# A change to a kernel

A Trainium2 kernel in raw Bass. Each change is traced through the code before it is run; then its result is given, and at the end why.

## The inputs

From the reference program:

~~~python
D_MODEL = 1024
BATCH = 1
SEQ = 512
DEPTH = 1
DEC_BATCH = 8
DEC_SEQ = 8
PAST_LEN = 2048
PAGE_SIZE = 128
HEAD_DIM = 64
D_ATTN = D_MODEL // 2
N_HEADS = D_ATTN // HEAD_DIM
N_KV_HEADS = N_HEADS // 4
GQA_GROUP = N_HEADS // N_KV_HEADS
KV_DIM = N_KV_HEADS * HEAD_DIM
N_BRANCH = 3
CMP_LEN = 32
CMP_STRIDE = 16
CMP_HIDDEN = HEAD_DIM
SEL_BLOCK = 64
N_SEL = 16
WINDOW = 512
ROT_DIM = HEAD_DIM // 4
ROPE_THETA = 500000.0
D_CONV = D_MODEL - D_ATTN
CONV_W = 3
D_MIX = D_ATTN + D_CONV
D_FF = ((8 * D_MODEL + 3 * 256 - 1) // (3 * 256)) * 256
N_IN = D_ATTN + 2 * N_BRANCH * KV_DIM + N_BRANCH * N_HEADS + 3 * D_CONV
Q_BLOCK = 64
EPS = 1e-6
NEG_INF = -1e30
SEL_BONUS = 1e3
kernel_name = 'hymba_nsa_shortconv_adaln_step'
~~~

The reference program's inputs, by name, type and shape:

~~~text
x_prompt: float32 [1, 512, 1024]
x_sample: float32 [8, 8, 1024]
cache_k_cmp: float32 [1, 160, 128, 2, 64]
cache_v_cmp: float32 [1, 160, 128, 2, 64]
cache_k_slc: float32 [1, 160, 128, 2, 64]
cache_v_slc: float32 [1, 160, 128, 2, 64]
state_k_win: float32 [1, 8, 512, 2, 64]
state_v_win: float32 [1, 8, 512, 2, 64]
state_conv: float32 [1, 8, 2, 512]
page_table: int32 [8, 16]
c_prompt: float32 [1, 1024]
c_sample: float32 [8, 1024]
w_ada: float32 [1, 1024, 6144]
b_ada: float32 [1, 6144]
ln1_g: float32 [1, 1024]
w_in: float32 [1, 1024, 2840]
q_norm_g: float32 [1, 64]
k_norm_g: float32 [1, 3, 64]
pe_cmp: float32 [1, 32, 64]
w_ck1: float32 [1, 2048, 64]
w_ck2: float32 [1, 64, 64]
w_cv1: float32 [1, 2048, 64]
w_cv2: float32 [1, 64, 64]
w_conv: float32 [1, 3, 512]
attn_out_g: float32 [1, 512]
conv_out_g: float32 [1, 512]
w_o: float32 [1, 1024, 1024]
ln2_g: float32 [1, 1024]
w_gu: float32 [1, 1024, 5632]
w_down: float32 [1, 2816, 1024]
~~~

## The kernel

This version passes the check below. Parts that the changes do not touch are left out, as marked.

~~~python
from contextlib import ExitStack
import concourse.bass as bass
import numpy as np
from concourse import mybir
ALU = mybir.AluOpType
ACT = mybir.ActivationFunctionType
AX = mybir.AxisListType.X
F32 = mybir.dt.float32
F32R = mybir.dt.float32r
I32 = mybir.dt.int32
U32 = mybir.dt.uint32
D = 1024
SEQ, NB, NQ = 512, 8, 8
TS = NB * NQ
TOK = SEQ + TS
HALF = TOK // 2
HD, NH, NKV, G = 64, 8, 2, 4
KV = NKV * HD
PAST = 2048
CH = PAST // 16
NC = CH - 1
PCH = SEQ // 16
PNC = PCH - 1
NF = 2816
NFT = NF // 128
# ... lines 26 to 29 left out
QS = HD ** -0.5
WR = 4
CR = 4
TM = [128, 128, 128, 128, TS]
TQ, TKC, TVC, TKS, TVS, TKW, TVW, TG, TEND = 0, 512, 640, 768, 896, 1024, 1152, 1280, 1304
C_ID, C_ROPE, C_ROPEC, C_CAUS, C_CMB, C_CM01, C_NEW, C_WIN, C_OVL, C_TRI, C_SEL, C_ONE, C_P8, C_END = np.cumsum(
# ... lines 36 to 39 left out
ADA_STEPS = 10
# ... lines 41 to 59 left out
    for gp in range(4):
# ... lines 61 to 73 left out
def plan_banks():
    ring, wide, low_ring, extra = [], [], [], []
# ... lines 76 to 86 left out
    for u in range(19):
        if u < 17:
            ring += [("xt", u + 1, i) for i in range(4)]
        if u < 18:
# ... lines 91 to 108 stand in the diff
        low_ring += [("pcS", t, 0), ("pcS", t, 1), ("pcPT", t, 0), ("pcPT", t, 1)]
        wide.append(("pO", t, 0))
        for br in range(2):
            wide.append(("pO", t, 1 + br))
# ... lines 113 to 118 left out
    before = len(ring)
# ... lines 120 to 150 left out
def decoder_kernel(nc, a, o):
# ... lines 152 to 154 left out
    with ExitStack() as ctx:
# ... lines 156 to 162 left out
        def sem(name):
            return ctx.enter_context(nc.semaphore(name))
        bank = [ctx.enter_context(nc.psum_tensor(f"bank{i}", [128, 512], F32)) for i in range(8)]
        bank_filled = [sem(f"bank_filled{i}") for i in range(8)]
        bank_free = [sem(f"bank_free{i}") for i in range(8)]
        cst = sb("cst", C_END)
# ... lines 169 to 171 left out
        kTc = hbuf[:, 0:2048].rearrange("p (b s n) -> p b s n", b=2, s=2)
        pT = hbuf[:, 2048:4096].rearrange("p (s n) -> p s n", s=16)
# ... lines 174 to 186 left out
        late = arena[:, CR * 2048:NFT * TOK]
        hcT = late[:, 0:4 * TOK].rearrange("p (f n) -> p f n", f=4)
        yrs = late[:, 4 * TOK:5 * TOK]
        modss = late[0:9, 0:2048]
# ... lines 191 to 199 stand in the diff
        osm = late[0:TS, 0:1536].rearrange("p (h c n) -> p h c n", h=8, c=3)
        otmp = late[:, 1536:2048]
        ulr = late[0:18, 3800:4312]
# ... lines 203 to 208 stand in the diff
        mem = sb("mem", 4 * TOK + 2048 + 7168)
        vTt = mem[:, 0:4 * TOK]
# ... lines 211 to 214 left out
        qTp = att[:, 0:2048].rearrange("p (g n) -> p g n", g=4)
        gbc = att[:, 5120:7168].rearrange("p (s n) -> p s n", s=2)
        qblk = att[:, 2048:2560]
        kTp = att[:, 2560:3584].rearrange("p (x n) -> p x n", x=2)
        kTn = att[:, 3584:3712].rearrange("p (x n) -> p x n", x=2)
        kcm = att[:, 3712:4864].rearrange("p (b n) -> p b n", b=9)
# ... lines 221 to 226 left out
        wnd = winb.rearrange("p (x b n) -> p x b n", x=2, b=2)
# ... lines 228 to 235 left out
        gat = sb("gat", 120)
        gate = gat[:, :].rearrange("p (t h c) -> p t h c", t=5, h=8)
        small = sb("small", 256)
        selb = sb("selb", 512)
# ... lines 240 to 261 left out
        consts_loaded, gains_loaded, c_loaded, comp_w_loaded, bias_loaded, conv_state_loaded, pages_loaded = (
            sem(n) for n in ("consts_loaded", "gains_loaded", "c_loaded", "comp_w_loaded", "bias_loaded",
                             "conv_state_loaded", "pages_loaded"))
        x_loaded = [sem(f"x_loaded{t}") for t in range(5)]
        w_loaded = [sem(f"w_loaded{i}") for i in range(WR)]
        cache_loaded = [sem(f"cache_loaded{i}") for i in range(CR)]
        win_loaded, xin_loaded, rows_back, rows_out, stored, kvc_stored = (
            sem(n) for n in ("win_loaded", "xin_loaded", "rows_back", "rows_out", "stored", "kvc_stored"))
        dve_step, act_step = sem("dve_step"), sem("act_step")
        (cleared, scrow_ready, x_square, x_root, xn_ready, idx_ready, hT_ready, u_end_ready, y_ready, y_square, y_inv,
         vT_ready, v_scaled, half_ready, pre_ready, silu_ready, nrm_square, nrm_root, nrm_done, gate_exp, gates_ready,
         c_exp, c_prob, c_group, sel_ready, s_min, s_exp, o_row, p_in, p_exp, p_prob, p_soft, attn_ready, a_square,
         a_root, a_ready, x1_ready, x1_square, x1_root, x1n_ready, dn_read, out_ready, hi_ready, lo_ready,
         h_low, h_high, h_low2) = (sem(n) for n in (
# ... lines 276 to 279 left out
        def ps(key):
            return bank[at[key][0]]
        def want_free(eng, key):
            b, n = at[key]
            if n:
                eng.wait_ge(bank_free[b], n)
        def want_filled(eng, key):
            b, n = at[key]
            eng.wait_ge(bank_filled[b], n + 1)
        def want_emptied(eng, key):
            b, n = at[key]
            eng.wait_ge(bank_free[b], n + 1)
        def fills(ins, key):
            ins.then_inc(bank_filled[at[key][0]], 1)
        def frees(ins, key):
            ins.then_inc(bank_free[at[key][0]], 1)
# ... lines 296 to 303 left out
        for gp in range(4):
            caches += [("cache_k_slc", 2 * gp + b, ("T", gp, 3, b)) for b in range(2)]
            caches += [("cache_v_slc", 2 * gp + b, ("O", gp, 0)) for b in range(2)]
        def cache(eng, i):
            eng.wait_ge(cache_loaded[i % CR], 16 * (i // CR + 1))
            return cring[:, i % CR, :].rearrange("p (s n) -> p s n", s=16)
# ... lines 310 to 349 left out
        def _(sp):
            for t in range(5):
                sp.dma_start(xs[0:TM[t], t, :], tok_rows("x_prompt", "x_sample", t)).then_inc(x_loaded[t], 16)
            for dst, c0, w in ((modss[:, 0:2048], 0, 2048), (modss2, 3 * D, 2048),
                               (grow[:, 0:D], 2 * D, D), (grow[:, D:2 * D], 5 * D, D)):
                sp.dma_start(dst, a["b_ada"][0:1, c0:c0 + w].to_broadcast([9, w])).then_inc(bias_loaded, 16)
            def load(i):
# ... lines 357 to 365 left out
                dst, k0, nk, w = wch[:, i % WR], 512 * kh, 4, 512
                if kind == "gu":
                    for x in range(2):
                        c0 = x * NF + 256 * n
# ... lines 370 to 373 left out
                src, c0 = a[{"ada": "w_ada", "in": "w_in", "cv": "w_in", "wo": "w_o", "dn": "w_down"}[kind]], 512 * n
                if kind == "in":
                    w = min(512, TEND - c0)
                if kind == "cv":
                    c0 = TEND + 512 * (0, 2, 1)[n]
# ... lines 379 to 387 left out
            def store(dst, src):
                sp.dma_start(dst, src).then_inc(stored, 16)
# ... lines 390 to 392 left out
            for c0, name in ((TKC, "p_k_cmp"), (TVC, "p_v_cmp")):
                sp.dma_start(out_rows(name), pj[:, 0:4, c0:c0 + 128]).then_inc(kvc_stored, 16)
# ... lines 395 to 406 left out
            sp.wait_ge(nrm_done, 6)
# ... lines 408 to 419 left out
            for gp in range(4):
                sp.wait_ge(o_row, gp + 1)
                sp.dma_start(o_rows[2 * gp:2 * gp + 2].rearrange("b h q n -> (b h q) n"),
                             orows[:, 192 * gp:192 * gp + 192]).then_inc(rows_out, 16)
            sp.wait_ge(rows_out, 64)
            for b in range(NB):
                sp.dma_start(late[NQ * b:NQ * b + NQ, 0:1536].rearrange("q (h n) -> q h n", h=8),
                             o_rows[b].rearrange("h q n -> q h n")).then_inc(rows_back, 16)
            want_filled(sp, ("O", 3, 1))
            for t in range(5):
                sp.dma_start(xin[0:TM[t], t, :], tok_rows("x_prompt", "x_sample", t)).then_inc(xin_loaded, 16)
            for i in range(done + WR, len(chunks)):
                load(i)
            for n in range(2):
                for t in range(5):
                    sp.wait_ge(out_ready, 5 * n + t + 1)
                    dst = o["y_prompt"][0, 128 * t:128 * t + 128, :] if t < 4 else o["y_sample"].rearrange("b q d -> (b q) d")
                    count += store(dst[:, 512 * n:512 * n + 512], xs[0:TM[t], t, 512 * n:512 * n + 512])
            sp.wait_ge(kvc_stored, 32)
            sp.wait_ge(stored, 16 * count)
        @block.gpsimd
        def _(pool):
            for b in range(NB):
                pt = a["page_table"]
                pool.dma_start(pti[:, b:b + 1], bass.AP(pt.tensor, 16 * b, [[1, 16], [0, 8], [1, 1]])).then_inc(pages_loaded, 16)
            pool.wait_ge(idx_ready, 1)
            loaded = 0
            def window(gp):
                for x, w in enumerate("kv"):
                    if gp:
                        want_filled(pool, ("O", gp - 1, 1))
                    for b in range(2):
                        pool.dma_start(wnd[:, x, b, :], a[f"state_{w}_win"][0, 2 * gp + b].rearrange("(c s) k d -> c (s k d)", s=4)
                                       ).then_inc(win_loaded, 16)
            for i, (name, b, last) in enumerate(caches):
                if i >= CR:
                    want_filled(pool, caches[i - CR][2])
                slot = cring[:, i % CR, :]
                if b is None:
                    pool.wait_ge(kvc_stored, 32)
                    pool.dma_start(slot[0:PCH, :], o[name].rearrange("l b (c s) k d -> (l b c) (s k d)", s=16)
                                   ).then_inc(cache_loaded[i % CR], 16)
                else:
                    pool.indirect_dma_start(slot, None, a[name].rearrange("l n (c s) k d -> (l n c) (s k d)", s=16),
                                            bass.IndirectOffsetOnAxis(idx[:, b:b + 1], 0)).then_inc(cache_loaded[i % CR], 16)
                if i == 18:
                    window(0)
                if i >= 22 and (i - 22) % 4 == 0:
                    window((i - 18) // 4)
            for t in range(4):
                pool.wait_ge(h_high, t + 1)
                cols = slice(128 * t, 128 * t + 128)
                for k0, n, z, zl in hlo_at[1:]:
                    ins = low(pool, zl[:, :, cols], z[:, :, cols], hhi[:, k0:k0 + n, cols])
                ins.then_inc(h_low2, 1)
        def spread_chunks(copy, u, i, n):
# ... lines 476 to 481 left out
        def _(act):
            steps = [0]
            def link(ins):
                steps[0] += 1
                ins.then_inc(act_step, 1)
                act.wait_ge(act_step, steps[0])
            act.dma_start(cst[:, :], a["consts"]).then_inc(consts_loaded, 16)
# ... lines 489 to 496 left out
            act.dma_start(gains[:, 0:64], a["q_norm_g"].to_broadcast([128, 64])).then_inc(gains_loaded, 16)
# ... lines 498 to 522 left out
            for n in range(3):
# ... lines 524 to 526 left out
                for t in range(5):
                    want_filled(act, ("in", n, t))
                    dst, src = pj[0:TM[t], t, 512 * n:512 * n + w], ps(("in", n, t))[0:TM[t], 0:w]
                    if n == 0:
                        dst = dst.rearrange("p (g k d) -> p g k d", g=4, k=2)
                        src = src.rearrange("p (k g d) -> p g k d", k=2, g=4)
# ... lines 533 to 546 left out
            def nrm(i):
                act.wait_ge(nrm_square, i + 1)
                P, n = NORMS[i][1], NORMS[i][2]
                act.activation(small[0:P, 64:64 + n], small[0:P, 32:32 + n], ACT.Sqrt, bias=epst[0:P, 0:1], scale=1.0 / HD
                               ).then_inc(nrm_root, 1)
# ... lines 552 to 558 left out
            for u in range(18):
# ... lines 560 to 567 left out
                act.copy(half[:, :, 0:m], ps(("pre", u))[64:128, 0:2 * n].rearrange("p (k c) -> p k c", k=2)[:, :, 1:n]
                         ).then_inc(half_ready, 1)
                want_emptied(act, ("pre", u))
                if u:
# ... lines 572 to 579 stand in the diff
                want_filled(act, ("kct", i))
# ... lines 581 to 619 stand in the diff
                for hh in range(2):
                    want_filled(act, ("pcPT", t, hh))
                    frees(act.copy(ppTc[:, 4 * hh:4 * hh + 4, :],
                                   ps(("pcPT", t, hh))[0:PNC, :].rearrange("p (h n) -> p h n", h=4)), ("pcPT", t, hh))
                for br in range(2):
                    for i in range(NH + 1):
                        if i < NH:
                            want_emptied(act, ("pS", t, br, i))
                            w = 128 * (t + 1)
                            c0 = 128 + 8 * br + i
                            act.activation(psb[:, i % 2, 0:w], psb[:, i % 2, 0:w], ACT.Exp, bias=small[:, 144 + i:145 + i],
                                           scale=-1.0, accum_out=small[:, c0:c0 + 1]).then_inc(p_soft, 1)
# ... lines 632 to 707 left out
        def _(dve):
            steps = [0]
            def link(ins):
                steps[0] += 1
                ins.then_inc(dve_step, 1)
                dve.wait_ge(dve_step, steps[0])
# ... lines 714 to 716 left out
            dve.memset(qblk, 0.0).then_inc(cleared, 1)
# ... lines 718 to 722 left out
            def evac(key, dst, src):
                want_filled(dve, key)
                frees(dve.tensor_copy(dst, src), key)
# ... lines 726 to 752 left out
            for n in range(ADA_FIRST):
                ada_rows(n)
                if n == 3:
# ... lines 756 to 763 left out
                    for k in range(8):
                        dve.tensor_scalar(hT[:, k, 0:SEQ], hT[:, k, 0:SEQ], mod[:, 0, 0, k, 0:1], mod[:, 0, 1, k, 0:1],
                                          ALU.mult, ALU.add).then_inc(hT_ready, 1)
# ... lines 767 to 813 left out
            def norm_rope(i):
                name, P, n, t0, nt, nh, gain = NORMS[i]
                if name == "kcm":
                    for b in range(t0, t0 + nt):
                        want_emptied(dve, ("cmp", 2 * b))
                    v = kcm[0:P, t0:t0 + nt, :]
                else:
                    for t in range(t0, t0 + nt):
                        want_emptied(dve, ("in", {"q": 0, "ks": 1, "kw": 2}[name], t))
                    c0 = {"q": TQ, "ks": TKS, "kw": TKW}[name]
                    v = pj[0:P, t0:t0 + nt, c0:c0 + 64 * nh]
                v = v.rearrange("p t (h d) -> p t h d", h=nh)
                q = sqb[0:P, 0:64 * n].rearrange("p (t h d) -> p t h d", t=nt, h=nh)
                link(dve.tensor_tensor(q, v, v, ALU.mult))
                dve.tensor_reduce(small[0:P, 32:32 + n], q, AX, ALU.add).then_inc(nrm_square, 1)
                dve.wait_ge(nrm_root, i + 1)
                link(dve.reciprocal(small[0:P, 32:32 + n], small[0:P, 64:64 + n]))
                rs = small[0:P, 32:32 + n].rearrange("p (t h) -> p t h", t=nt).unsqueeze(3).to_broadcast([P, nt, nh, 64])
                link(dve.tensor_tensor(v, v, rs, ALU.mult))
                gn = gains[0:P, 64 * gain:64 * gain + 64].unsqueeze(1).unsqueeze(1).to_broadcast([P, nt, nh, 64])
                link(dve.tensor_tensor(v, v, gn, ALU.mult))
                if name == "kcm":
                    cs = cst[0:P, C_ROPEC:C_ROPEC + 16].unsqueeze(1).to_broadcast([P, nt, 16])
                else:
                    cs = cst[0:P, C_ROPE + 16 * t0:C_ROPE + 16 * (t0 + nt)].rearrange("p (t c) -> p t c", t=nt)
                cos, sin = (cs[:, :, x:x + 8].unsqueeze(2).to_broadcast([P, nt, nh, 8]) for x in (0, 8))
                x1, x2 = v[:, :, :, 0:8], v[:, :, :, 8:16]
                r = [ropb[0:P, 256 * j:256 * j + 8 * n].rearrange("p (t h d) -> p t h d", t=nt, h=nh) for j in range(4)]
                dve.tensor_tensor(r[0], x1, cos, ALU.mult)
                dve.tensor_tensor(r[1], x2, sin, ALU.mult)
                dve.tensor_tensor(r[2], x2, cos, ALU.mult)
                link(dve.tensor_tensor(r[3], x1, sin, ALU.mult))
                dve.tensor_tensor(x1, r[0], r[1], ALU.subtract)
                dve.tensor_tensor(x2, r[2], r[3], ALU.add).then_inc(nrm_done, 1)
                dve.wait_ge(nrm_done, i + 1)
# ... lines 849 to 858 left out
            for u in range(18):
# ... lines 860 to 868 left out
                frees(dve.tensor_tensor(half[:, :, 0:m], half[:, :, 0:m],
                                        ps(("pre", u))[0:64, 0:2 * n].rearrange("p (k c) -> p k c", k=2)[:, :, 0:m], ALU.add),
# ... lines 871 to 882 stand in the diff
                want_filled(dve, key)
                for k in range(2):
                    r = slice(64 * k, 64 * k + 64)
# ... lines 886 to 905 stand in the diff
                vj = imps[:, :].unsqueeze(2).to_broadcast([128, NC1, NC1])
                r1, r2 = (z.rearrange("p (j i) -> p j i", j=NC1) for z in (rk1, rk2))
                dve.tensor_tensor(r1, vi, vj, ALU.is_gt)
                link(dve.tensor_tensor(r2, vi, vj, ALU.is_equal))
                link(dve.tensor_tensor(rk2, rk2, cst[:, C_TRI:C_TRI + 900], ALU.mult))
                link(dve.tensor_tensor(rk1, rk1, rk2, ALU.add))
                link(dve.tensor_reduce(sel32[:, 1:31], r1, AX, ALU.add))
# ... lines 913 to 954 stand in the diff
                    key = ("O", gp, x)
# ... lines 956 to 964 left out
            for t in range(4):
# ... lines 966 to 988 left out
                def add_branch(x):
# ... lines 990 to 1003 left out
                    if x == 2:
                        dve.tensor_tensor(ov, ov, ot, ALU.add).then_inc(attn_ready, 1)
# ... lines 1006 to 1022 left out
            dve.wait_ge(rows_back, 128)
            ov = pj[0:TS, 4, 0:512].rearrange("p (h d) -> p h d", h=8)
            ot = otmp[0:TS, :].rearrange("p (h d) -> p h d", h=8)
            for x in range(3):
# ... lines 1027 to 1030 left out
                if x == 2:
                    dve.tensor_tensor(ov, ov, ot, ALU.add).then_inc(attn_ready, 1)
# ... lines 1033 to 1061 left out
            dve.wait_ge(stored, 16 * N_STORED)
            dve.wait_ge(kvc_stored, 32)
            dve.wait_ge(xin_loaded, 80)
            for n in range(2):
                cols = slice(512 * n, 512 * n + 512)
                for t in range(6):
                    if n and t:
                        second_norm(t - 1)
                    if t < 5:
# ... lines 1071 to 1076 left out
                        dve.tensor_tensor(xs[0:P, t, cols], x1t[0:P, i % 2, :], xin[0:P, t, cols], ALU.add).then_inc(x1_ready, 1)
# ... lines 1078 to 1118 left out
            for n in range(2):
                cols = slice(512 * n, 512 * n + 512)
                for t in range(5):
# ... lines 1122 to 1127 left out
                    dve.tensor_tensor(xs[0:P, t, cols], yt[0:P, i % 2, :], xs[0:P, t, cols], ALU.add).then_inc(out_ready, 1)
# ... lines 1129 to 1132 left out
        def _(pe):
            def turn(dst, src):
                P = src.shape[0]
                return pe.transpose(dst, src, ident[0:P, 0:P])
# ... lines 1137 to 1188 left out
            for n in range(3):
                w = min(512, TEND - 512 * n)
                for t in range(5):
                    key = ("in", n, t)
                    want_free(pe, key)
                    for kh in range(2):
                        wt = weights(pe, ("in", n, kh))
                        for k in range(4):
                            kk = 4 * kh + k
                            if n == 0 and t == 0:
                                pe.wait_ge(hT_ready, kk + 1)
# ... lines 1200 to 1235 left out
            for u in range(19):
# ... lines 1237 to 1247 left out
                if u:
                    key, m, x = ("cmp", u - 1), (NC if u <= 16 else PNC), (u - 1) % 2
                    want_free(pe, key)
                    pe.wait_ge(silu_ready, u)
                    for k in range(2):
# ... lines 1253 to 1267 stand in the diff
                    want_free(pe, key)
                    for t in (range(4), (4,))[s]:
                        c0 = 128 * (t % 4)
# ... lines 1271 to 1273 left out
            for x, c in enumerate((TKS, TKW)):
                key = ("kT", x)
                want_free(pe, key)
                for t in range(4):
                    ins = turn(ps(key)[:, 128 * t:128 * t + 128], pj[:, t, c:c + 128])
                fills(ins, key)
            want_free(pe, ("kTn",))
# ... lines 1281 to 1291 stand in the diff
                    bb = 2 * gp + b
# ... lines 1293 to 1302 stand in the diff
                fills(pe.matmul(ps(key)[:, 0:32], cpx, cst[0:NC, C_OVL:C_OVL + 32],
                                start=True, stop=True), key)
                key = ("cO", gp)
                want_free(pe, key)
                want_emptied(pe, ("cPT", gp))
                for b in range(2):
# ... lines 1309 to 1342 stand in the diff
                    bb = 2 * gp + b
# ... lines 1344 to 1349 stand in the diff
                    pe.wait_ge(s_exp, 2 * gp + (1 if i < 4 else 2))
                    if i < 5:
                        src = wsb[:, 0:512] if i == 4 else ssb[:, 512 * i:512 * i + 512]
                        for s in range(4):
                            ins = turn(ps(key)[:, 128 * s:128 * s + 128], src[:, 128 * s:128 * s + 128])
                    else:
# ... lines 1356 to 1361 stand in the diff
                    key = ("O", gp, x)
                    want_free(pe, key)
                    for b in range(2):
                        r = slice(64 * b, 64 * b + 64)
# ... lines 1366 to 1376 stand in the diff
                want_emptied(pe, ("kT", x))
            for t in range(4):
# ... lines 1379 to 1404 left out
                for br in range(2):
                    okey = ("pO", t, 1 + br)
                    want_free(pe, okey)
                    for i in range(NH + 2):
                        if i < NH:
# ... lines 1410 to 1413 left out
                            n, kk = divmod(8 * (2 * t + br) + i, ADA_STEPS)
# ... lines 1415 to 1424 left out
                        if i >= 2:
                            h = i - 2
                            want_emptied(pe, ("pPT", t, br, h))
                            c0 = (TVS, TVW)[br] + 64 * (h // G)
# ... lines 1429 to 1440 left out
            def gate_rows(l):
                for n in range(2):
                    want_emptied(pe, ("ada", (4, 10)[l] + n))
                    for s in range(2):
                        key, P = ("gate", l, n, s), (128, TS)[s]
                        want_free(pe, key)
                        c0 = 1024 * l + 512 * n
# ... lines 1448 to 1451 left out
            def project_out(n, t):
# ... lines 1453 to 1455 left out
                for kk in range(8):
                    wt = weights(pe, ("wo", n, kk // 4))
                    src = oT if kk < 4 else vT
# ... lines 1459 to 1497 left out
            for n in range(2):
                for kc in range(6):
# ... lines 1500 to 1502 left out
                    for t in range(5):
# ... lines 1504 to 1506 left out
                        ins = products(ps(key)[0:TM[t], :],
                                       [((hi[:, cols], lo[:, cols]), (wv[:, 0, 512 * k:512 * k + 512], wv[:, 1, 512 * k:512 * k + 512]))
                                        for k, (hi, lo) in enumerate(acts)], kc == 0, kc == 5)
                        if kc == 5:
                            fills(ins, key)
# ... lines 1512 to 1519 stand in the diff
        "pe_cmp", "w_ck1", "w_ck2", "w_cv1", "w_cv2", "w_conv", "attn_out_g", "conv_out_g", "w_o", "ln2_g", "w_gu", "w_down"]
_OUTS = [("y_prompt", (1, SEQ, D)), ("y_sample", (NB, NQ, D))]
# ... lines 1522 to 1532 left out
    arrays, ins, outs = {}, {}, {}
# ... lines 1534 to 1537 left out
        ins[name] = nc.dram_tensor(f"in_{name}", x.shape, _mybir.dt.from_np(x.dtype), kind="ExternalInput").ap()
# ... lines 1539 to 1543 left out
~~~

## The check

Each version is built for the chip and then run in the instruction-level simulator with its race detector on. The run must end, and the outputs must be finite and agree with the reference within bounds. A version can fail by a data race, a semaphore race, a deadlock, NaN or inf, wrong values, a read of memory that it has not written, or a refusal by the build. The simulator fills memory that was never written with NaN and refuses most reads of bytes that still belong to an earlier tile. The race detector takes semaphore waits and drains, with what follows from them, as order. Queue order serves between TensorE's matmuls and transposes, except in the row-tile case below; on another engine it does not order a compute instruction's write after an earlier compute instruction's read, whatever the distance. It also counts as data races, when nothing orders them, two engines on one PSUM bank and 32-partition quadrant, reads included; two matmuls from different row tiles of one tiling mode into one bank and quadrant; and two Pool instructions in which different Q7 cores both read or both write the same 16 partitions, the cores being counted from each operand's start partition. A wait on an engine's compute instruction covers its earlier compute instructions. Most reads of SBUF or PSUM bytes last written under another tensor's name are refused, padding included.

## Change 1, to the kernel above

~~~diff
--- before.py
+++ after.py
@@ -91,18 +91,23 @@
             ring.append(("pre", u))
         if u:
             ring.append(("cmp", u - 1))
-    ring += [("kct", i) for i in range(3)]
     ring += [("qT", g, s) for g in range(4) for s in range(2)]
     ring += [("kT", x) for x in range(2)] + [("kTn",)]
+    ring += [("kct", i) for i in range(3)]
+    def turned(gp, c):
+        return [("T", gp, c, b) for b in range(2)]
+    ring += [("cS", 0)] + turned(0, 0) + [("cPT", 0)] + turned(0, 1) + [("imp", 0)]
+    wide.append(("cO", 0))
     for gp in range(4):
-        ring += [("cS", gp), ("cPT", gp), ("imp", gp)]
-        wide.append(("cO", gp))
-    for gp in range(4):
-        for c in range(5):
-            ring += [("T", gp, c, b) for b in range(2)]
-            if c:
-                ring.append(("S", gp, c - 1))
+        more = gp < 3
+        ring += [("S", gp, 0)] + turned(gp, 2) + [("S", gp, 1)]
+        ring += [("cS", gp + 1)] * more
+        ring += turned(gp, 3) + [("S", gp, 2)] + turned(gp, 4) + [("S", gp, 3)]
+        ring += [("cPT", gp + 1)] * more
         ring += [("S", gp, 4), ("Sn", gp)]
+        if more:
+            ring += turned(gp + 1, 0) + turned(gp + 1, 1) + [("imp", gp + 1)]
+            wide.append(("cO", gp + 1))
         ring += [("PT", gp, i) for i in range(6)]
         wide += [("O", gp, 0), ("O", gp, 1)]
     for t in range(4):
@@ -191,9 +196,6 @@
         sqb = late[:, 0:2048]
         ropb = late[:, 2048:3072]
         ssb, wsb = late[:, 0:2112], late[:, 2112:2688]
-        csb, ctb, rk1, rk2 = late[:, 0:NC], late[0:NC, 128:256], late[:, 256:1156], late[:, 1156:2056]
-        cpg = late[0:NC, 2056:2088].rearrange("p (a q) -> p a q", a=4)
-        cpx = late[0:NC, 3072:3200]
         pTw = late[:, 2688:3200].rearrange("p (s n) -> p s n", s=4)
         psb = late[:, 2688:3712].rearrange("p (s n) -> p s n", s=2)
         x1t = late[:, 2688:3712].rearrange("p (s n) -> p s n", s=2)
@@ -203,6 +205,9 @@
         uvT = sb("uvT", 4 * TOK)
         uT = uvT[:, :].rearrange("p (f n) -> p f n", f=4)
         oT = uT
+        rk1, rk2 = uvT[:, 768:1668], late[:, 3200:4100]
+        csb, ctb, cpx = uvT[:, 1668:1668 + NC], uvT[0:NC, 1800:1928], uvT[0:NC, 1928:2056]
+        cpg = uvT[0:NC, 2056:2088].rearrange("p (a q) -> p a q", a=4)
         crow, scrow = uvT[0:9, 0:D], uvT[0:9, D:2 * D]
         sgb = uvT[:, 0:2 * TOK].rearrange("p (s n) -> p s n", s=2)
         yt = uvT[:, 2 * TOK:2 * TOK + 1024].rearrange("p (s n) -> p s n", s=2)
@@ -572,8 +577,13 @@
                     want_filled(act, ("cmp", u - 1))
                 x = u % 2
                 act.activation(slu[:, :, 0:m], half[:, :, 0:m], ACT.Silu, bias=pebt[:, x:x + 1]).then_inc(silu_ready, 1)
-            nrm(6)
-            nrm(7)
+            for g in range(G):
+                want_filled(act, ("qT", g, 0))
+                frees(act.copy(qTp[:, g, :], ps(("qT", g, 0))[:, :]), ("qT", g, 0))
+            for x in range(2):
+                want_filled(act, ("kT", x))
+                frees(act.copy(kTp[:, x, :], ps(("kT", x))[:, :]), ("kT", x))
+            nrm(8)
             act.activation(gat[:, 0:96].rearrange("p (t n) -> p t n", t=4), pj[:, 0:4, TG:TEND], ACT.Exp, scale=-1.0).then_inc(gate_exp, 1)
             act.activation(gat[0:TS, 96:120], pj[0:TS, 4, TG:TEND], ACT.Exp, scale=-1.0).then_inc(gate_exp, 1)
             for i in range(3):
@@ -581,39 +591,53 @@
                 nb, m = (4, NC) if i < 2 else (1, PNC)
                 frees(act.copy(kcT[:, 4 * i:4 * i + nb, 0:m],
                                ps(("kct", i))[:, :].rearrange("p (b n) -> p b n", b=4)[:, 0:nb, 0:m]), ("kct", i))
-            for g in range(G):
-                want_filled(act, ("qT", g, 0))
-                frees(act.copy(qTp[:, g, :], ps(("qT", g, 0))[:, :]), ("qT", g, 0))
-            for x in range(2):
-                want_filled(act, ("kT", x))
-                frees(act.copy(kTp[:, x, :], ps(("kT", x))[:, :]), ("kT", x))
-            for gp in range(4):
+            def cmp_exp(gp):
                 want_emptied(act, ("cS", gp))
                 act.activation(csb, csb, ACT.Exp, bias=small[:, 100:101], scale=-1.0, accum_out=small[:, 101:102]).then_inc(c_exp, 1)
+            def cmp_turned(gp):
                 want_filled(act, ("cPT", gp))
                 if gp:
                     want_filled(act, ("cO", gp - 1))
                 frees(act.copy(ctb, ps(("cPT", gp))[0:NC, 0:128]), ("cPT", gp))
+            def cmp_rows(gp):
                 want_filled(act, ("cO", gp))
                 for i in range(4):
                     r = slice(32 * i, 32 * i + 32)
                     ins = act.copy(orow[r, gp, 0, :], ps(("cO", gp))[r, 64 * (i % 2):64 * (i % 2) + 64])
                 frees(ins, ("cO", gp))
+            def key_part(gp, c):
+                want_filled(act, ("T", gp, c, 0))
+                if c >= 2:
+                    want_filled(act, ("S", gp, c - 2))
+                elif gp:
+                    want_filled(act, ("S", gp - 1, c + 3))
+                frees(act.copy(kTc[:, 0, c % 2, :], ps(("T", gp, c, 0))[:, :]), ("T", gp, c, 0))
+            cmp_exp(0)
+            key_part(0, 0)
+            cmp_turned(0)
+            key_part(0, 1)
+            cmp_rows(0)
             for gp in range(4):
-                for c in range(5):
-                    want_filled(act, ("T", gp, c, 0))
-                    if c >= 2:
-                        want_filled(act, ("S", gp, c - 2))
-                    elif gp:
-                        want_filled(act, ("S", gp - 1, c + 3))
-                    frees(act.copy(kTc[:, 0, c % 2, :], ps(("T", gp, c, 0))[:, :]), ("T", gp, c, 0))
+                more = gp < 3
+                key_part(gp, 2)
+                if more:
+                    cmp_exp(gp + 1)
+                key_part(gp, 3)
+                key_part(gp, 4)
+                if more:
+                    cmp_turned(gp + 1)
                 act.wait_ge(s_min, gp + 1)
                 act.activation(ssb, ssb, ACT.Exp, bias=small[:, 112:113], scale=-1.0, accum_out=small[:, 114:115]).then_inc(s_exp, 1)
                 act.activation(wsb, wsb, ACT.Exp, bias=small[:, 113:114], scale=-1.0, accum_out=small[:, 115:116]).then_inc(s_exp, 1)
+                if more:
+                    key_part(gp + 1, 0)
+                    key_part(gp + 1, 1)
                 for i in (0, 2, 4):
                     want_filled(act, ("PT", gp, i))
                     dst = pTw if i == 4 else pT[:, 4 * i:4 * i + 4, :]
                     frees(act.copy(dst, ps(("PT", gp, i))[:, :].rearrange("p (s n) -> p s n", s=4)), ("PT", gp, i))
+                if more:
+                    cmp_rows(gp + 1)
             for t in range(4):
                 act.wait_ge(p_in, t + 1)
                 act.activation(pct[:, :], pct[:, :], ACT.Exp, scale=QS).then_inc(p_exp, 1)
@@ -871,12 +895,6 @@
                       ("pre", u))
             cmp_evac(16)
             cmp_evac(17)
-            norm_rope(6)
-            norm_rope(7)
-            dve.wait_ge(gate_exp, 2)
-            for z in (gat[:, 0:96], gat[0:TS, 96:120]):
-                link(dve.tensor_scalar(z, z, 1.0, None, ALU.add))
-                link(dve.reciprocal(z, z))
             qv = qblk.rearrange("p (b k g q) -> p b k g q", b=8, k=2, g=4)
             for g in range(G):
                 key = ("qT", g, 1)
@@ -886,20 +904,28 @@
                     ins = dve.tensor_copy(qv[r, :, k, g, :], ps(key)[r, 0:TS].rearrange("p (b q) -> p b q", b=8))
                 frees(ins, key)
             evac(("kTn",), kTn, ps(("kTn",))[:, 0:128].rearrange("p (x n) -> p x n", x=2))
-            for gp in range(4):
+            norm_rope(8)
+            dve.wait_ge(gate_exp, 2)
+            for z in (gat[:, 0:96], gat[0:TS, 96:120]):
+                link(dve.tensor_scalar(z, z, 1.0, None, ALU.add))
+                link(dve.reciprocal(z, z))
+            def cmp_scores(gp):
                 key = ("cS", gp)
                 want_filled(dve, key)
                 if gp:
                     want_filled(dve, ("cPT", gp - 1))
                 frees(dve.tensor_tensor_reduce(csb, ps(key)[:, 0:NC], cst[:, C_CAUS:C_CAUS + NC], -QS, 3e38, ALU.add, ALU.min,
                                                small[:, 100:101]), key)
+            def cmp_probs(gp):
                 dve.wait_ge(c_exp, gp + 1)
                 link(dve.reciprocal(small[:, 102:103], small[:, 101:102]))
                 dve.tensor_scalar(csb, csb, small[:, 102:103], None, ALU.mult).then_inc(c_prob, 1)
+            def cmp_groups(gp):
                 want_emptied(dve, ("cPT", gp))
                 link(dve.tensor_reduce(cpg, ctb.rearrange("p (a g q) -> p a q g", a=4, g=4), AX, ALU.add))
                 dve.tensor_copy(cpx.rearrange("p (a g q) -> p a g q", a=4, g=4), cpg.unsqueeze(2).to_broadcast([NC, 4, 4, 8])
                                 ).then_inc(c_group, 1)
+            def cmp_select(gp):
                 evac(("imp", gp), imps[:, :], ps(("imp", gp))[:, 1:31])
                 want_emptied(dve, ("imp", gp))
                 vi = imps[:, :].unsqueeze(1).to_broadcast([128, NC1, NC1])
@@ -913,42 +939,65 @@
                 link(dve.tensor_scalar(sel32[:, 1:31], sel32[:, 1:31], NSEL_FREE - 0.5, NEG, ALU.is_gt, ALU.mult))
                 link(dve.tensor_copy(selb[:, 128 * gp:128 * gp + 128].rearrange("p (j c) -> p j c", j=32),
                                      sel32[:, :].unsqueeze(2).to_broadcast([128, 32, 4])))
+            def key_part(gp, c):
+                if c >= 2:
+                    want_filled(dve, ("S", gp, c - 2))
+                elif gp:
+                    want_filled(dve, ("S", gp - 1, c + 3))
+                evac(("T", gp, c, 1), kTc[:, 1, c % 2, :], ps(("T", gp, c, 1))[:, :])
+            def masked(key, dst, src, mask, col):
+                want_filled(dve, key)
+                return dve.tensor_tensor_reduce(dst, src, mask, -QS, 3e38, ALU.add, ALU.min, small[:, 104 + col:105 + col])
+            def scores(gp, c):
+                key = ("S", gp, c)
+                if c < 4:
+                    m = selb[:, 128 * gp:128 * gp + 128].unsqueeze(1).to_broadcast([128, 4, 128])
+                    ins = masked(key, ssb[:, 512 * c:512 * c + 512].rearrange("p (s n) -> p s n", s=4),
+                                 ps(key)[:, :].rearrange("p (s n) -> p s n", s=4), m, c)
+                else:
+                    ins = masked(key, wsb[:, 0:512], ps(key)[:, :], cst[:, C_WIN:C_WIN + 512], 5)
+                frees(ins, key)
+            dve.wait_ge(stored, 16 * N_STORED)
+            cmp_scores(0)
+            key_part(0, 0)
+            cmp_probs(0)
+            key_part(0, 1)
+            cmp_groups(0)
+            cmp_select(0)
             for gp in range(4):
+                more = gp < 3
                 if gp:
                     want_filled(dve, ("PT", gp - 1, 5))
-                def masked(key, dst, src, mask, col):
-                    want_filled(dve, key)
-                    return dve.tensor_tensor_reduce(dst, src, mask, -QS, 3e38, ALU.add, ALU.min, small[:, 104 + col:105 + col])
-                def scores(c):
-                    key = ("S", gp, c)
-                    if c < 4:
-                        m = selb[:, 128 * gp:128 * gp + 128].unsqueeze(1).to_broadcast([128, 4, 128])
-                        ins = masked(key, ssb[:, 512 * c:512 * c + 512].rearrange("p (s n) -> p s n", s=4),
-                                     ps(key)[:, :].rearrange("p (s n) -> p s n", s=4), m, c)
-                    else:
-                        ins = masked(key, wsb[:, 0:512], ps(key)[:, :], cst[:, C_WIN:C_WIN + 512], 5)
-                    frees(ins, key)
-                for c in range(5):
-                    if c >= 2:
-                        want_filled(dve, ("S", gp, c - 2))
-                    elif gp:
-                        want_filled(dve, ("S", gp - 1, c + 3))
-                    evac(("T", gp, c, 1), kTc[:, 1, c % 2, :], ps(("T", gp, c, 1))[:, :])
-                    if c:
-                        scores(c - 1)
-                scores(4)
+                scores(gp, 0)
+                key_part(gp, 2)
+                scores(gp, 1)
+                if more:
+                    cmp_scores(gp + 1)
+                key_part(gp, 3)
+                scores(gp, 2)
+                key_part(gp, 4)
+                if more:
+                    cmp_probs(gp + 1)
+                scores(gp, 3)
+                scores(gp, 4)
                 nm = cst[:, C_NEW + 64 * gp:C_NEW + 64 * gp + 64]
                 masked(("Sn", gp), ssb[:, 2048:2112], ps(("Sn", gp))[:, 0:64], nm, 4)
                 frees(masked(("Sn", gp), wsb[:, 512:576], ps(("Sn", gp))[:, 64:128], nm, 6), ("Sn", gp))
                 want_emptied(dve, ("Sn", gp))
                 dve.tensor_reduce(small[:, 112:113], small[:, 104:109], AX, ALU.min)
                 dve.tensor_reduce(small[:, 113:114], small[:, 109:111], AX, ALU.min).then_inc(s_min, 1)
+                if more:
+                    cmp_groups(gp + 1)
+                    key_part(gp + 1, 0)
+                    key_part(gp + 1, 1)
                 for i in (1, 3, 5):
                     key = ("PT", gp, i)
                     if i == 5:
                         evac(key, pTn, ps(key)[0:TS, 0:256].rearrange("p (x n) -> p x n", x=2))
                     else:
                         evac(key, pT[:, 4 * i:4 * i + 4, :], ps(key)[:, :].rearrange("p (s n) -> p s n", s=4))
+                if more:
+                    cmp_select(gp + 1)
                 dve.wait_ge(s_exp, 2 * gp + 2)
                 link(dve.reciprocal(small[:, 116:118], small[:, 114:116]))
                 for x in range(2):
@@ -1253,15 +1302,7 @@
                         ins = pe.matmul(ps(key)[0:m, 64 * k:64 * k + 64], slu[:, k, 0:m], w2[:, 64 * x:64 * x + 64],
                                         start=True, stop=True)
                     fills(ins, key)
-            pe.wait_ge(nrm_done, 8)
-            for i in range(3):
-                key = ("kct", i)
-                want_free(pe, key)
-                for b in range(4 * i, min(4 * i + 4, 9)):
-                    m = NC if b < 8 else PNC
-                    c0 = 128 * (b - 4 * i)
-                    ins = turn(ps(key)[:, c0:c0 + m], kcm[0:m, b, :])
-                fills(ins, key)
+            pe.wait_ge(nrm_done, 6)
             for g in range(G):
                 for s in range(2):
                     key = ("qT", g, s)
@@ -1281,11 +1322,20 @@
             for x, c in enumerate((TKS, TKW)):
                 ins = turn(ps(("kTn",))[:, 64 * x:64 * x + 64], pj[0:TS, 4, c:c + 128])
             fills(ins, ("kTn",))
+            pe.wait_ge(nrm_done, 9)
+            for i in range(3):
+                key = ("kct", i)
+                want_free(pe, key)
+                for b in range(4 * i, min(4 * i + 4, 9)):
+                    m = NC if b < 8 else PNC
+                    c0 = 128 * (b - 4 * i)
+                    ins = turn(ps(key)[:, c0:c0 + m], kcm[0:m, b, :])
+                fills(ins, key)
             for g in range(G):
                 want_emptied(pe, ("qT", g, 1))
             for i in range(3):
                 want_emptied(pe, ("kct", i))
-            for gp in range(4):
+            def cmp_scores(gp):
                 key = ("cS", gp)
                 want_free(pe, key)
                 for b in range(2):
@@ -1293,10 +1343,12 @@
                     ins = pe.matmul(ps(key)[64 * b:64 * b + 64, 0:NC], qblk[:, 64 * bb:64 * bb + 64], kcT[:, bb, 0:NC],
                                     start=True, stop=True)
                 fills(ins, key)
+            def cmp_turn(gp):
                 key = ("cPT", gp)
                 want_free(pe, key)
                 pe.wait_ge(c_prob, gp + 1)
                 fills(turn(ps(key)[0:NC, 0:128], csb), key)
+            def cmp_values(gp):
                 key = ("imp", gp)
                 want_free(pe, key)
                 pe.wait_ge(c_group, gp + 1)
@@ -1309,34 +1361,29 @@
                     ins = pe.matmul(ps(key)[64 * b:64 * b + 64, 0:128], ctb[:, 64 * b:64 * b + 64], vcm[0:NC, 2 * gp + b, :],
                                     start=True, stop=True)
                 fills(ins, key)
-            want_emptied(pe, ("kTn",))
-            for gp in range(4):
-                i0 = 18 + 4 * gp
-                def score(c):
-                    key = ("S", gp, c)
+            def turn_keys(gp, c):
+                for b in range(2):
+                    key = ("T", gp, c, b)
                     want_free(pe, key)
-                    for b in range(2):
-                        want_emptied(pe, ("T", gp, c, b))
-                    for b in range(2):
-                        bb = 2 * gp + b
-                        ins = pe.matmul(ps(key)[64 * b:64 * b + 64, :], qblk[:, 64 * bb:64 * bb + 64], kTc[:, b, c % 2, :],
-                                        start=True, stop=True)
+                    if c < 4:
+                        kk = cache(pe, 18 + 4 * gp + b)[:, 4 * c:4 * c + 4, :]
+                    else:
+                        pe.wait_ge(win_loaded, 64 * (gp + 1))
+                        kk = wnd[:, 0, b, :].rearrange("p (s n) -> p s n", s=4)
+                    for i in range(4):
+                        ins = turn(ps(key)[:, 128 * i:128 * i + 128], kk[:, i, :])
                     fills(ins, key)
-                for c in range(5):
-                    for b in range(2):
-                        key = ("T", gp, c, b)
-                        want_free(pe, key)
-                        if c < 4:
-                            kk = cache(pe, i0 + b)[:, 4 * c:4 * c + 4, :]
-                        else:
-                            pe.wait_ge(win_loaded, 64 * (gp + 1))
-                            kk = wnd[:, 0, b, :].rearrange("p (s n) -> p s n", s=4)
-                        for i in range(4):
-                            ins = turn(ps(key)[:, 128 * i:128 * i + 128], kk[:, i, :])
-                        fills(ins, key)
-                    if c:
-                        score(c - 1)
-                score(4)
+            def score(gp, c):
+                key = ("S", gp, c)
+                want_free(pe, key)
+                for b in range(2):
+                    want_emptied(pe, ("T", gp, c, b))
+                for b in range(2):
+                    bb = 2 * gp + b
+                    ins = pe.matmul(ps(key)[64 * b:64 * b + 64, :], qblk[:, 64 * bb:64 * bb + 64], kTc[:, b, c % 2, :],
+                                    start=True, stop=True)
+                fills(ins, key)
+            def score_new(gp):
                 key = ("Sn", gp)
                 want_free(pe, key)
                 for b in range(2):
@@ -1344,6 +1391,7 @@
                     ins = pe.matmul(ps(key)[64 * b:64 * b + 64, 0:128], qblk[:, 64 * bb:64 * bb + 64],
                                     kTn.rearrange("p x n -> p (x n)"), start=True, stop=True)
                 fills(ins, key)
+            def turn_probs(gp):
                 for i in range(6):
                     key = ("PT", gp, i)
                     want_free(pe, key)
@@ -1356,6 +1404,7 @@
                         turn(ps(key)[0:TS, 0:128], ssb[:, 2048:2112])
                         ins = turn(ps(key)[0:TS, 128:256], wsb[:, 512:576])
                     fills(ins, key)
+            def values(gp):
                 for i in range(6):
                     want_emptied(pe, ("PT", gp, i))
                 for x in range(2):
@@ -1366,11 +1415,38 @@
                         if x:
                             vv, pp, ns, vc = wnd[:, 1, b, :].rearrange("p (s n) -> p s n", s=4), pTw, 4, TVW
                         else:
-                            vv, pp, ns, vc = cache(pe, i0 + 2 + b), pT, 16, TVS
+                            vv, pp, ns, vc = cache(pe, 20 + 4 * gp + b), pT, 16, TVS
                         for s in range(ns):
                             pe.matmul(ps(key)[r, 0:128], pp[:, s, r], vv[:, s, :], start=s == 0, stop=False)
                         ins = pe.matmul(ps(key)[r, 0:128], pTn[:, x, r], pj[0:TS, 4, vc:vc + 128], start=False, stop=True)
                     fills(ins, key)
+            want_emptied(pe, ("kTn",))
+            cmp_scores(0)
+            turn_keys(0, 0)
+            cmp_turn(0)
+            turn_keys(0, 1)
+            cmp_values(0)
+            for gp in range(4):
+                more = gp < 3
+                score(gp, 0)
+                turn_keys(gp, 2)
+                score(gp, 1)
+                if more:
+                    cmp_scores(gp + 1)
+                turn_keys(gp, 3)
+                score(gp, 2)
+                turn_keys(gp, 4)
+                score(gp, 3)
+                if more:
+                    cmp_turn(gp + 1)
+                score(gp, 4)
+                score_new(gp)
+                if more:
+                    turn_keys(gp + 1, 0)
+                    turn_keys(gp + 1, 1)
+                    cmp_values(gp + 1)
+                turn_probs(gp)
+                values(gp)
             for g in range(G):
                 want_emptied(pe, ("qT", g, 0))
             for x in range(2):
@@ -1512,8 +1588,9 @@
                     if kc < 5:
                         ins.then_inc(dn_read, 1)
 NORMS = [("q", 128, 32, 0, 4, 8, 0), ("q", TS, 8, 4, 1, 8, 0), ("ks", 128, 8, 0, 4, 2, 2), ("ks", TS, 2, 4, 1, 2, 2),
-         ("kw", 128, 8, 0, 4, 2, 3), ("kw", TS, 2, 4, 1, 2, 3), ("kcm", NC, 16, 0, 8, 2, 1), ("kcm", PNC, 2, 8, 1, 2, 1)]
-NORM_AT = [0, 1, 2, 3, 4, 5]
+         ("kw", 128, 8, 0, 4, 2, 3), ("kw", TS, 2, 4, 1, 2, 3), ("kcm", NC, 8, 0, 4, 2, 1),
+         ("kcm", NC, 8, 4, 4, 2, 1), ("kcm", PNC, 2, 8, 1, 2, 1)]
+NORM_AT = [0, 1, 2, 3, 4, 5, 10, 17]
 N_STORED = 3 + 1 + 1 + 2 + 8 + 2 + 1 + 8 + 2
 _INS = ["x_prompt", "x_sample", "cache_k_cmp", "cache_v_cmp", "cache_k_slc", "cache_v_slc", "state_k_win", "state_v_win",
         "state_conv", "page_table", "c_prompt", "c_sample", "w_ada", "b_ada", "ln1_g", "w_in", "q_norm_g", "k_norm_g",
~~~

### Trace

1. The diff, hunk by hunk.
 - `plan_banks`: `kct` moves after `kTn`. `cS`, `T`, `cPT`, `imp` and `S` are interleaved on the ring, and `cO` is placed among the `O` keys in `wide`.
 - Views: `rk1`, `csb`, `ctb`, `cpx` and `cpg` move to `uvT`; `rk2` moves to `late[:, 3200:4100]`.
 - ACT: copies of `qT`/`kT` come before `nrm(8)`. New helpers `cmp_exp`, `cmp_turned`, `cmp_rows`, `key_part` run compression for gp+1 inside gp.
 - DVE: `norm_rope(6)` and `(7)` after the u loop become `norm_rope(8)`. There are matching helpers and a wait on `stored`.
 - PE: `nrm_done` 6 and then 9; helpers reordered, with `turn_keys(gp + 1, 0)` and `(gp + 1, 1)` before `values(gp)`.
 - `NORMS` has 9 entries; `NORM_AT` has 8, the new ones being 10 and 17.
 - The Pool block and the `caches` list are not altered.

2. Bank plan against PE order. For a middle gp, PE fills S0, T2 (two), S1, cS', T3, S2, T4, S3, cPT', S4, Sn, T'0, T'1, imp', then cO' in wide, then PT0 to PT5, then O0, O1. The plan lists the same ring order, and wide has cO' before `("O", gp, 0)`. The prologue cS0, T00, cPT0, T01, imp0 also agrees. For gp = 3, `* more` gives an empty list and the PE branches are skipped. The order agrees.

3. New views. In `uvT` (4 * 576 = 2304 columns): rk1 768..1668, csb 1668..1795, ctb 1800..1928, cpx 1928..2056, cpg 2056..2088. They are disjoint and in range. `rk2` at late 3200..4100 is clear of `pTw` (2688..3200), `ssb` and `wsb`. It overlaps `ulr` (3800..4312), so does a pending store still read those bytes? DVE has `dve.wait_ge(stored, 16 * N_STORED)` before `cmp_scores(0)`. Whether all 28 stores are issued before SP's `o_row` loop lies in lines left out.

4. Norms. `("kcm", NC, 8, 0, 4, 2, 1)` waits for cmp 0, 2, 4, 6 emptied, and the next waits for cmp 8..14. Entry 8 waits for cmp 16, which `cmp_evac(16)` has just emptied. The total is 9, matching `pe.wait_ge(nrm_done, 9)`. How the loop consults `NORM_AT` is left out. No printed line contradicts the change.

5. Reuse of the compression buffers. Does DVE overwrite `csb` for gp+1 while PE turns it? `want_filled(dve, ("cPT", gp - 1))` stands before the write. `ctb` is rewritten by ACT only after `want_filled(act, ("cO", gp - 1))`, and that PE matmul follows `c_group`, so DVE's reduce is covered too. `cpx` is rewritten after DVE has waited on the earlier `imp` to be filled. These close.

6. Keys for gp+1 taken early: are the cache pages there? PE's `turn_keys(gp + 1, 0)` runs before `values(gp)`. For gp = 0 it calls `cache(pe, 18 + 4 * 1 + b)`, that is i = 22 and i = 23. For i = 23 it waits on `cache_loaded[3] >= 16 * (23 // 4 + 1)` = 96.

 Who issues load 23? Pool, in list order. Per gp the list has two k entries, then two v entries; PE's index 18 + 4gp makes 18, 19 the keys of gp 0, 20, 21 its values, and 22, 23 the keys of gp 1.

7. Pool walked from i = 18.
 - i = 18: load, then `window(0)`, with no wait because `if gp:` is false.
 - i = 19, 20, 21: loads, once earlier slots are free.
 - i = 22: `want_filled(pool, caches[18][2])`, that is `("T", 0, 3, 0)`, which PE fills in gp = 0. The load into slot 2 is issued.
 - After the load, `if i >= 22 and (i - 22) % 4 == 0: window((i - 18) // 4)` holds, so `window(1)` runs inside the same trip.
 - `window(1)` first executes `want_filled(pool, ("O", gp - 1, 1))` = `("O", 0, 1)`.
 - i = 23 comes only after that wait. Its gather is the sixth increment of 16 on `cache_loaded[3]` (i = 3, 7, 11, 15, 19, 23), so 96 cannot be met without it.

8. Can `("O", 0, 1)` be filled before load 23? Its fill is in `values(0)`, x = 1. In the new PE stream for gp = 0 the tail is `score(0, 4)`, `score_new(0)`, `turn_keys(1, 0)`, `turn_keys(1, 1)`, `cmp_values(1)`, `turn_probs(0)`, `values(0)`. In `turn_keys(1, 0)`, b = 0 passes with load 22, then b = 1 stops at load 23. TensorE may pull a weight load ahead, but the Trainium skill (TensorE: Matmul & The Clock Gate) states that matmuls start and complete in program order, and the explicit semaphore wait stands in that stream. So `values(0)` is not reached.

 The cycle is PE waits for load 23, load 23 stands behind Pool's wait for `("O", 0, 1)`, and that fill stands behind PE's wait. Could another engine issue load 23 or the `O` increment? `fills(ins, key)` in `values` is the only fill of `O`, and the Pool loop is the only user of `caches` that loads. Nothing breaks it. In the earlier order `values(0)` preceded the keys of gp 1, so the same Pool wait could end.

9. A second place: DVE evacuates `imp'` in `cmp_select(gp + 1)`, after its copies of PT1, PT3, PT5. On the ring `imp'` is followed directly by PT0 to PT5. With six or fewer ring banks, one of those PT keys would need `imp'` freed while DVE waits for PT5: another cycle. The number of ring banks is in lines left out, so this stays only possible.

10. Does anything fail earlier? The waits before PE's gp = 0 tail close: `cmp_turn(1)` needs `c_prob` 2, reached through `cmp_exp(1)` and `cmp_probs(1)`; cache loads 18 and 19 need no window wait beyond `window(0)`. No printed race, bad operand or unwritten read was found ahead of step 8.

11. Weighing: the Pool and PE cycle of steps 7 and 8 holds on every schedule and rests wholly on printed lines; the bank cycle of step 9 depends on unseen numbers. The forecast is that PE stops at load 23 in gp = 0, Pool stops in `window(1)`, and the run does not end.

Verdict before the run: it deadlocks (chance of passing: 3 in 100).

### Result

The version deadlocked.

~~~text
DeadlockException: Deadlock detected!
simulate(): machine quiescent with 14 timeline(s) still parked — deadlock:
  Core 0: PE waits for PL, PL waits for PE.
  Core 0: PE is stuck at I-5279 (Matmult, kernel.py:1185): cache_loaded3 (Sem135) is 80 and must be >= 96. PL I-429 (DMACopy, kernel.py:468) would add 16, but comes 5 instructions after I-421, where PL is stuck; 2 more instructions would add to it.
  Core 0: PL is stuck at I-421 (DMACopy, kernel.py:457): bank_filled7 (Sem107) is 0 and must be >= 2. PE I-5300 (Matmult, kernel.py:1361) would add 1, but comes 17 instructions after I-5279, where PE is stuck; 11 more instructions would add to it.
  Core 0: SP is stuck at I-161 (DMACopy, kernel.py:427): o_row (Sem171) is 0 and must be >= 1. DVE I-2531 (TensorCopy, kernel.py:1013) would add 1, but comes 26 instructions after I-2490, where DVE is stuck; 3 more instructions would add to it.
  Core 0: ACT is stuck at I-913 (EventSemaphore, just before kernel.py:614): bank_filled5 (Sem105) is 34 and must be >= 35. PE I-5288 (Matmult, kerne
~~~

## Trying a fix

Steps 7 and 8 found it: PE's `cache_loaded3` 80 against 96 is missing load 23; PL's `bank_filled7` 0 against 2 is `window(1)` awaiting `("O", 0, 1)`. Pool must issue load 23 before that wait. Step 9's likely `imp'` and PT5 cycle is mended as well.

~~~diff
--- before.py
+++ after.py
@@ -470,6 +470,6 @@
                 if i == 18:
                     window(0)
-                if i >= 22 and (i - 22) % 4 == 0:
-                    window((i - 18) // 4)
+                if i >= 23 and (i - 23) % 4 == 0:
+                    window((i - 19) // 4)
             for t in range(4):
                 pool.wait_ge(h_high, t + 1)
@@ -991,4 +991,5 @@
                     key_part(gp + 1, 0)
                     key_part(gp + 1, 1)
+                    cmp_select(gp + 1)
                 for i in (1, 3, 5):
                     key = ("PT", gp, i)
@@ -997,6 +998,4 @@
                     else:
                         evac(key, pT[:, 4 * i:4 * i + 4, :], ps(key)[:, :].rearrange("p (s n) -> p s n", s=4))
-                if more:
-                    cmp_select(gp + 1)
                 dve.wait_ge(s_exp, 2 * gp + 2)
                 link(dve.reciprocal(small[:, 116:118], small[:, 114:116]))
~~~

Load 23 now waits only for `("T", 0, 3, 1)`; windows 1 to 3 follow loads 23, 27 and 31, before the value loads. `imp'` is freed before DVE waits for PT1, PT3 and PT5, and its fill needs only `cmp_groups` and ACT's `ctb`, both earlier. With six ring banks every other reuse closes. Aliases of `uvT` and `late` in left-out lines could still hide a race, the main remaining risk. Chance of passing: 77 in 100.

The patched version passed the check.

The run confirms that the three edits together end the deadlock; it was not run on a chip, and no hunk was tested alone. The window move cures the cycle. The six ring banks are a guess at left-out lines. "its fill needs only" is false: `imp'` also passes `want_free(pe, key)`. At most its `evac` had to precede PT5; moving all of `cmp_select` gives up its place behind the PT copies. No other place shows.

## Why change 1 failed

The rule is that each stream stops at its first unmet wait: nothing behind it in PE's or Pool's order is issued. It comes from the code and the message. Before the change `values(gp)` stood ahead of the next keys in PE's stream, which kept Pool's window wait harmless.

A chip would hang too: both are plain semaphore waits, and the Trainium skill (Debugging Trainium Hangs) names unsatisfiable waits as a cause.

The trace in hindsight. Steps 6 to 8 decided it and hold. Step 9's second cycle rested on an unseen number of ring banks; PE stopped before its first `PT` fill, and the patched version moves `cmp_select` ahead of the PT copies, so no run shows whether that cycle would have stopped the failing version. Step 3 (stores issued before the `o_row` loop) and step 4 (`NORM_AT`) rested on left-out lines. The run passed beyond gp = 0's prologue, with SP stopped at its first `o_row` wait, so DVE's wait on `stored` was met.

To carry over. When one engine's stream is reordered to fetch the next group's data before finishing the current group, walk the unchanged loading queue in its issue order and check that no load it needs stands behind a wait for the work just postponed.
